# Expert loop of the mixture layer: the second half of the down projection in plain fp32, with a five-piece split ring and its semaphores recounted

A Trainium2 kernel in raw Bass, reviewed for correctness before it was run.

## The reference

~~~python
import math
import jax, jax.numpy as jnp
from jax import lax
import numpy as np
D_MODEL = 1024
BATCH = 1
SEQ = 512
DEPTH = 1
PLE_DIM = 256
ATTN_WIDTH = D_MODEL // 2
DIFF_HEADS = 4
DIFF_HEAD_DIM = ATTN_WIDTH // DIFF_HEADS // 2
CONV_WIDTH = D_MODEL // 2
CONV_KERNEL = 31
N_EXPERTS = 32
TOP_K = 4
EXPERT_FF = D_MODEL
SWIGLU_ALPHA = 1.702
SWIGLU_LIMIT = 7.0
Q_BLOCK = 128
MOE_BLOCK = 128
EPS = 1e-5
IN_COLS = 3 * ATTN_WIDTH + 2 * CONV_WIDTH + 2 * D_MODEL
kernel_name = "hybrid_diffattn_conformer_moe_ple"
def rms_norm(x, g):
    x32 = x.astype(jnp.float32)
    y = x32 * lax.rsqrt(jnp.mean(x32 * x32, axis=-1, keepdims=True) + EPS)
    return (y * g.astype(jnp.float32)).astype(x.dtype)
def layer_norm(x, g, b):
    x32 = x.astype(jnp.float32)
    mu = jnp.mean(x32, axis=-1, keepdims=True)
    xc = x32 - mu
    y = xc * lax.rsqrt(jnp.mean(xc * xc, axis=-1, keepdims=True) + EPS)
    return (y * g.astype(jnp.float32) + b.astype(jnp.float32)).astype(x.dtype)
def diff_attention(q, k, v, lam, lam_init, g_subln):
    B, S, _ = q.shape
    H, d = DIFF_HEADS, DIFF_HEAD_DIM
    q32 = q.reshape(B, S, H, 2, d).astype(jnp.float32)
    k32 = k.reshape(B, S, H, 2, d).astype(jnp.float32)
    v = v.reshape(B, S, H, 2 * d)
    scale = d ** -0.5
    kpos = jnp.arange(S)
    def block(i):
        q0 = i * Q_BLOCK
        qb = lax.dynamic_slice_in_dim(q32, q0, Q_BLOCK, axis=1)
        s = jnp.einsum('bqhcd,bkhcd->bhcqk', qb, k32) * scale
        qpos = q0 + jnp.arange(Q_BLOCK)
        s = jnp.where(qpos[:, None] >= kpos[None, :], s, -jnp.inf)
        pr = jax.nn.softmax(s, axis=-1)
        attn = pr[:, :, 0] - lam * pr[:, :, 1]
        return jnp.einsum('bhqk,bkhe->bqhe', attn.astype(v.dtype), v)
    o = lax.map(block, jnp.arange(S // Q_BLOCK))
    o = jnp.transpose(o, (1, 0, 2, 3, 4)).reshape(B, S, H, 2 * d)
    o = rms_norm(o, g_subln) * (1.0 - lam_init)
    return o.reshape(B, S, H * 2 * d)
def conformer_conv(c, w_dw, b_dw, g_ln, b_ln):
    z = c[..., :CONV_WIDTH] * jax.nn.sigmoid(c[..., CONV_WIDTH:])
    z = lax.conv_general_dilated(
        z, w_dw[:, None, :], window_strides=(1,),
        padding=[(CONV_KERNEL - 1, 0)],
        dimension_numbers=('NWC', 'WIO', 'NWC'),
        feature_group_count=CONV_WIDTH) + b_dw
    z = layer_norm(z, g_ln, b_ln)
    return jax.nn.silu(z)
def moe(u, w_router, b_router, w_gu, b_gu, w_down, b_down):
    B, S, D = u.shape
    N = B * S
    A = N * TOP_K
    xt = u.reshape(N, D)
    logits = (xt @ w_router + b_router).astype(jnp.float32)
    top_val, top_idx = lax.top_k(logits, TOP_K)
    gates = jax.nn.softmax(top_val, axis=-1).astype(xt.dtype)
    e_flat = top_idx.reshape(A)
    order = jnp.argsort(e_flat)
    e_sorted = e_flat[order]
    tok_sorted = order // TOP_K
    g_sorted = gates.reshape(A)[order]
    counts = jnp.bincount(e_flat, length=N_EXPERTS)
    start = jnp.cumsum(counts) - counts
    padded = (counts + MOE_BLOCK - 1) // MOE_BLOCK * MOE_BLOCK
    pend = jnp.cumsum(padded)
    pstart = pend - padded
    pos_sorted = pstart[e_sorted] + (jnp.arange(A) - start[e_sorted])
    n_blocks = -(-A // MOE_BLOCK) + N_EXPERTS
    R = n_blocks * MOE_BLOCK
    row_tok = jnp.zeros((R,), jnp.int32).at[pos_sorted].set(tok_sorted.astype(jnp.int32))
    row_gate = jnp.zeros((R,), xt.dtype).at[pos_sorted].set(g_sorted)
    block_expert = jnp.clip(
        jnp.searchsorted(pend, jnp.arange(n_blocks) * MOE_BLOCK, side='right'),
        0, N_EXPERTS - 1)
    def expert_block(args):
        e, rows = args
        xb = xt[rows]
        gu = xb @ w_gu[e] + b_gu[e]
        gate = jnp.minimum(gu[:, ::2], SWIGLU_LIMIT)
        lin = jnp.clip(gu[:, 1::2], -SWIGLU_LIMIT, SWIGLU_LIMIT)
        glu = gate * jax.nn.sigmoid(gate * SWIGLU_ALPHA)
        return ((lin + 1.0) * glu) @ w_down[e] + b_down[e]
    y = lax.map(expert_block, (block_expert, row_tok.reshape(n_blocks, MOE_BLOCK)))
    y = y.reshape(R, D) * row_gate[:, None]
    out = jnp.zeros((N, D), xt.dtype).at[row_tok].add(y)
    return out.reshape(B, S, D)
def setup_inputs(seed: int = 0) -> dict:
    key = jax.random.key(seed)
    ks = iter(jax.random.split(key, 32))
    def nrm(shape, fan_in):
        return jax.random.normal(next(ks), shape, jnp.float32) * (fan_in ** -0.5)
    def gain(shape):
        return 1.0 + 0.02 * jax.random.normal(next(ks), shape, jnp.float32)
    def small(shape, s=0.02):
        return s * jax.random.normal(next(ks), shape, jnp.float32)
    L, D, E, F = DEPTH, D_MODEL, N_EXPERTS, EXPERT_FF
    return {
        "x": jax.random.normal(next(ks), (BATCH, SEQ, D), jnp.float32),
        "p": jax.random.normal(next(ks), (DEPTH, BATCH, SEQ, PLE_DIM), jnp.float32),
        "g_mix": gain((L, D)),
        "w_in": nrm((L, D, IN_COLS), D),
        "lambda_q1": small((L, DIFF_HEAD_DIM), 0.1),
        "lambda_k1": small((L, DIFF_HEAD_DIM), 0.1),
        "lambda_q2": small((L, DIFF_HEAD_DIM), 0.1),
        "lambda_k2": small((L, DIFF_HEAD_DIM), 0.1),
        "g_subln": gain((L, 2 * DIFF_HEAD_DIM)),
        "w_attn_out": nrm((L, ATTN_WIDTH, D), ATTN_WIDTH),
        "w_dw": nrm((L, CONV_KERNEL, CONV_WIDTH), CONV_KERNEL),
        "b_dw": small((L, CONV_WIDTH)),
        "g_conv_ln": gain((L, CONV_WIDTH)),
        "b_conv_ln": small((L, CONV_WIDTH)),
        "w_conv_out": nrm((L, CONV_WIDTH, D), CONV_WIDTH),
        "w_o": nrm((L, D, D), D),
        "g_ffn": gain((L, D)),
        "w_router": nrm((L, D, E), D),
        "b_router": small((L, E), 0.01),
        "w_gate_up": nrm((L, E, D, 2 * F), D),
        "b_gate_up": small((L, E, 2 * F)),
        "w_down": nrm((L, E, F, D), F),
        "b_down": small((L, E, D)),
        "w_ple": nrm((L, PLE_DIM, D), PLE_DIM),
        "g_ple": gain((L, D)),
        "w_ple_gate": nrm((L, D, D), D),
        "g_final": gain((D,)),
    }
def reference(x, p, g_mix, w_in, lambda_q1, lambda_k1, lambda_q2, lambda_k2, g_subln,
              w_attn_out, w_dw, b_dw, g_conv_ln, b_conv_ln, w_conv_out, w_o, g_ffn,
              w_router, b_router, w_gate_up, b_gate_up, w_down, b_down,
              w_ple, g_ple, w_ple_gate, g_final):
    h = x
    splits = np.cumsum([ATTN_WIDTH, ATTN_WIDTH, ATTN_WIDTH, 2 * CONV_WIDTH, D_MODEL]).tolist()
    for i in range(DEPTH):
        u = rms_norm(h, g_mix[i])
        proj = u @ w_in[i]
        q, k, v, c_in, gate_a, gate_b = jnp.split(proj, splits, axis=-1)
        lam_init = 0.8 - 0.6 * math.exp(-0.3 * i)
        lam = (jnp.exp(jnp.sum(lambda_q1[i] * lambda_k1[i]).astype(jnp.float32))
               - jnp.exp(jnp.sum(lambda_q2[i] * lambda_k2[i]).astype(jnp.float32))
               + lam_init)
        a = diff_attention(q, k, v, lam, lam_init, g_subln[i]) @ w_attn_out[i]
        b = conformer_conv(c_in, w_dw[i], b_dw[i], g_conv_ln[i], b_conv_ln[i]) @ w_conv_out[i]
        m = jax.nn.sigmoid(gate_a) * a + jax.nn.sigmoid(gate_b) * b
        h = h + m @ w_o[i]
        h = h + moe(rms_norm(h, g_ffn[i]), w_router[i], b_router[i],
                    w_gate_up[i], b_gate_up[i], w_down[i], b_down[i])
        h = h + (p[i] @ w_ple[i]) * jax.nn.sigmoid(rms_norm(h, g_ple[i]) @ w_ple_gate[i])
    return rms_norm(h, g_final)
_drawn_inputs = setup_inputs
def setup_inputs(seed=0):
    import zlib
    import numpy as np
    out = dict(_drawn_inputs(seed))
    spreads = {}
    factors = {'b_conv_ln': 3.356,
     'b_gate_up': 6.061,
     'b_down': 6.936,
     'g_ple': 131.88,
     'g_final': 22.187,
     'g_conv_ln': 2.7,
     'g_subln': 2.771}
    for name, (base, spread) in spreads.items():
        noise = np.random.default_rng([zlib.crc32(name.encode()), seed]).standard_normal(out[name].shape)
        drawn = base * np.exp(spread * noise) if base else spread * noise
        out[name] = __import__('jax').numpy.asarray(drawn.astype(out[name].dtype))
    for name, factor in factors.items():
        out[name] = (out[name] * factor).astype(out[name].dtype)
    return out
~~~

## The kernel before

This version passed the check below.

Parts that the change does not touch are left out, as marked.

~~~python
from contextlib import ExitStack
import concourse.bass as bass
from concourse import mybir
F32 = mybir.dt.float32
F32R = mybir.dt.float32r
I32 = mybir.dt.int32
U32 = mybir.dt.uint32
ALU = mybir.AluOpType
ACT = mybir.ActivationFunctionType
AX_X = mybir.AxisListType.X
P = 128
BANK = 512
EPS = 1e-5
NEG = -1e30
SLOTS = 6
BT = P
def trunk_layer(nc, x, p, g_mix, w_in, lambda_q1, lambda_k1, lambda_q2, lambda_k2, g_subln,
                w_attn_out, w_dw, b_dw, g_conv_ln, b_conv_ln, w_conv_out, w_o, g_ffn,
                w_router, b_router, w_gate_up, b_gate_up, w_down, b_down,
                w_ple, g_ple, w_ple_gate, g_final, out):
    S, D = x.shape[1], x.shape[2]
    AW = w_attn_out.shape[1]
    CW = w_conv_out.shape[1]
    PLE = p.shape[3]
    E = w_router.shape[2]
    F = w_down.shape[2]
    TAPS = w_dw.shape[1]
    HD = g_subln.shape[1]
    H = AW // HD
    QD = HD // 2
    TOP = 4
    TB = S // P
    KD = D // P
    FT = F // P
    CT = CW // P
    PAD = TAPS - 1
    ZW = S + PAD + 2
    MAXB = S * TOP // BT + E
    SCALE = float(QD) ** -0.5
    LAM_INIT = 0.2
    ALPHA, LIMIT = 1.702, 7.0
    NB, PW, PC = 6, 1024, 4096 // 1024
    KP = KD // PC
    assert (S, D, AW, CW, E, F, H) == (512, 1024, 512, 512, 32, 1024, 4) and TB == 4
    x_t = x.rearrange("a (t q) d -> q (a t) d", q=P)
    p_t = p.rearrange("l a (t q) d -> q (l a t) d", q=P)
    out_t = out.rearrange("a (t q) d -> q (a t) d", q=P)
    u_rows = nc.dram_tensor("u_rows", (S, D), F32, kind="Internal").ap()
    sum_rows = nc.dram_tensor("sum_rows", (S + BT, D), F32, kind="Internal").ap()
    w_in_v = w_in.rearrange("l (k q) n -> q (l k) n", q=P)
    w_ao_v = w_attn_out.rearrange("l (k q) n -> q (l k) n", q=P)
# ... lines 52 to 62 left out
    at = {name: i for i, (name, _) in enumerate(dense)}
    uses = [len([i for i in range(len(dense)) if i % SLOTS == s]) for s in range(SLOTS)]
    with ExitStack() as ctx:
        def sb(name, shape, dt=F32):
            return ctx.enter_context(nc.sbuf_tensor(name, shape, dt))
        def sem(name):
            return ctx.enter_context(nc.semaphore(name))
        ps = ctx.enter_context(nc.psum_tensor("ps", [P, 8, BANK], F32))
        ring = sb("ring", [P, SLOTS, 4096])
        gB = [sb("gB0", [P, D]), sb("gB1", [P, D])]
        RW = 2048 + CT * ZW + 2048
        with ExitStack() as first_use:
            X, R1, UT, R2, R4 = (first_use.enter_context(nc.sbuf_tensor(name, [P, w], F32)) for name, w in
                          (("X", TB * D),
                           ("R1", 4096),
                           ("UT", KD * S),
                           ("R2", RW),
                           ("R4", 5120)))
        Xr, R1r = sb("Xr", [P, TB * D], F32R), sb("R1r", [P, 4096], F32R)
        UTr, R2r, R4r = sb("UTr", [P, KD * S], F32R), sb("R2r", [P, RW], F32R), sb("R4r", [P, 5120], F32R)
        x_sb = X[:, :].rearrange("p (t d) -> p t d", t=TB)
        o_tok = X[:, 0:2048].rearrange("p (t d) -> p t d", t=TB)
# ... lines 85 to 97 left out
        u_tok = R2[:, 0:4096].rearrange("p (t d) -> p t d", t=TB)
        ex = R4[:, 0:2048].rearrange("p (b c k) -> p b c k", b=2, c=2)
        a_T = R4[:, 2048:3072].rearrange("p (b s) -> p b s", b=2)
        sg = R4[:, 3072:5120].rearrange("p (t s) -> p t s", t=4)
        junk = R4[:, 0:D]
        xg = R4[0:BT, 0:1024]
        b_dn = R4[0:E, 2048:3072]
        y_sb = R4[0:BT, 1024:2048]
        x_hi = R4r[:, 2048:3072]
        x_lo = R4r[:, 3072:4096]
        h_hi = R4r[:, 4096:5120].rearrange("p (k n) -> p k n", k=FT)
        h_lo = Xr[:, 3072:4096].rearrange("p (k n) -> p k n", k=FT)
        bgu = R4[0:2 * E, 3072:5120]
        bgu_parts = R2r[0:2 * E, 4096:6144]
        w_hi = [R2r[:, i * PW:(i + 1) * PW] for i in range(4)] + [R1r[:, i * PW:(i + 1) * PW] for i in range(2)]
        w_lo = [UTr[:, i * PW:(i + 1) * PW] for i in range(4)] + [R1r[:, i * PW:(i + 1) * PW] for i in (2, 3)]
        gate_b, lin_b, sig_b, lg_b, h_tok = (X[:, 512 * i:512 * (i + 1)].rearrange("p (b n) -> p b n", b=2)
                                             for i in range(5))
        q0 = C0
        def rt(n):
            nonlocal q0
            q0 += n
            return R2[:, q0 - n:q0]
        lg = rt(TB * E).rearrange("p (t e) -> p t e", t=TB)
        eq = rt(TB * TOP * E).rearrange("p (t k e) -> p t k e", t=TB, k=TOP)
# ... lines 123 to 151 left out
        orr = sb("orr", [P, TB, H])
        epsc = sb("epsc", [P, 2])
        lam2 = sb("lam2", [P, 2])
        lame = sb("lame", [P, 2])
# ... lines 156 to 165 left out
        ge = sb("ge", [P, TB, TOP])
        gs = sb("gs", [P, TB])
        gr = sb("gr", [P, TB])
        gate = sb("gate", [P, TB, TOP])
# ... lines 170 to 259 left out
        scattered = sem("scattered")
        cols_ready = sem("cols_ready")
        from_ready = sem("from_ready")
        to_ready = sem("to_ready")
        x_turned = sem("x_turned")
        x_hi_ready = sem("x_hi_ready")
        hi_ready = sem("hi_ready")
        lo_ready = sem("lo_ready")
        piece_used = sem("piece_used")
        bgu_in = sem("bgu_in")
        bgu_hi = sem("bgu_hi")
        bgu_split = sem("bgu_split")
        sel_ready = sem("sel_ready")
        x_split = sem("x_split")
        h_turned = sem("h_turned")
        h_hi_ready = sem("h_hi_ready")
        h_split = sem("h_split")
        gu_done = sem("gu_done")
        gu_read = sem("gu_read")
        gate_ready = sem("gate_ready")
        sig_ready = sem("sig_ready")
        h_ready = sem("h_ready")
        dve_block = sem("dve_block")
        down_done = sem("down_done")
        y_ready = sem("y_ready")
        y_free = sem("y_free")
        passed = {"pe": sem("pe_passed"), "pool": sem("pool_passed")}
        h2_in = sem("h2_in")
        pg = sem("pg")
        pg_sig = sem("pg_sig")
        h3_half = sem("h3_half")
        out_ready = sem("out_ready")
        out_stored = sem("out_stored")
        SMALL = 11 * 16
# ... lines 294 to 296 left out
        block = ctx.enter_context(nc.Block())
        def slot_of(name):
            return ring[:, at[name] % SLOTS, :]
        def flat(dst, k):
            return dst.rearrange("p (k n) -> p k n", k=k)
        w_ple_sb = flat(ring[:, 2, 0:2048], PLE // P)
        p_sb = flat(ring[:, 2, 2048:3072], TB)
        pT = flat(ring[:, 2, 3072:4096], PLE // P)
        GUC = 4
        NPB = SLOTS * PC
        assert NPB % NB == 0
        w_gu_v = w_gate_up.rearrange("l e (k q) n -> q (l e) k n", q=P)
        w_dn_v = w_down.rearrange("l e (k q) n -> q (l e) k n", q=P)
        def expert_chunk(e, c):
            if c < GUC:
                return w_gu_v[:, bass.ds(e, 1), :, c * 512:(c + 1) * 512].rearrange("q e k n -> q (e k) n")
            c -= GUC
            return w_dn_v[:, bass.ds(e, 1), c * 4:(c + 1) * 4, :].rearrange("q e k n -> q (e k) n")
        def chunk_slot(c):
            return flat(ring[:, c, :], 8 if c < GUC else 4)
        @block.sync
        def _(sp):
            def load(dst, src):
                sp.dma_start(dst, src).then_inc(small_in, 16)
            for t in range(TB):
                sp.dma_start(x_sb[:, t, :], x_t[:, t, :]).then_inc(x_in[t], 16)
            for i, (name, src) in enumerate(dense):
                if i >= SLOTS:
                    sp.wait_ge(*multiplied[dense[i - SLOTS][0]])
                k = src.shape[1]
                n = k * src.shape[2]
                sp.dma_start(flat(slot_of(name)[:, 0:n], k), src).then_inc(ring_in[i % SLOTS], 16)
                if i == 0:
                    load(R1[0:TAPS, 0:512], w_dw.rearrange("l j c -> (l j) c"))
# ... lines 331 to 338 left out
                if name == "v":
                    sp.dma_start(gB[1][:, :], g_ffn.to_broadcast([P, D])).then_inc(gains_in[1], 16)
                if name == "wo1":
                    sp.wait_ge(branch, KD)
                    sp.dma_start(x_sb, x_t).then_inc(x_again, 16)
            for c in (1, 2, 3, 4, 5, 0):
                lies = max(i for i in range(len(dense)) if i % SLOTS == c)
                sp.wait_ge(*multiplied[dense[lies][0]])
                sp.dma_start(chunk_slot(c), expert_chunk(0, c)).then_inc(ring_in[c], 16)
            sp.wait_ge(tables, 1)
            with sp.Fori(1, E) as e:
                first = sp.value_load(starti[0:1, bass.ds(e, 1)], min_val=1, max_val=MAXB - 1)
                for c in range(SLOTS):
                    sp.wait_ge(lo_ready, first * NPB + (c + 1) * PC)
                    sp.dma_start(chunk_slot(c), expert_chunk(e, c)).then_inc(ring_in[c], 16)
            total = sp.value_load(starti[0:1, E:E + 1], min_val=1, max_val=MAXB - 1)
            for c in range(2):
                sp.wait_ge(lo_ready, total * NPB + (c + 1) * PC)
                sp.dma_start(flat(ring[:, c, :], KD), cols(w_pg_v, c)).then_inc(ring_in[c], 16)
            sp.wait_ge(lo_ready, total * NPB + 3 * PC)
            sp.dma_start(w_ple_sb, w_ple_v).then_inc(p_in, 16)
            sp.dma_start(p_sb, p_t).then_inc(p_in, 16)
            sp.wait_ge(y_free, total + 2)
            sp.dma_start(x_sb, sum_rows[0:S, :].rearrange("(t q) d -> q t d", q=P)).then_inc(h2_in, 16)
            for t in range(TB):
                sp.wait_ge(out_ready, t + 1)
                sp.dma_start(out_t[:, t, :], u_tok[:, t, :]).then_inc(out_stored, 16)
            sp.wait_ge(out_stored, 16 * TB)
        @block.gpsimd
        def _(pool):
# ... lines 369 to 388 left out
            nc.gpsimd.iota(spare[:, :], pattern=[[0, 1]], base=S, channel_multiplier=1,
                           allow_small_or_imprecise_dtypes=True).then_inc(consts, 1)
            nc.gpsimd.memset(epsc[:, 0:1], EPS).then_inc(consts, 1)
            nc.gpsimd.memset(epsc[:, 1:2], EPS / (1.0 - LAM_INIT) ** 2).then_inc(consts, 1)
            nc.gpsimd.memset(z[:, :, 0:PAD], 0.0).then_inc(zpad0, 1)
            pool.wait_ge(normed, 2 * TB)
# ... lines 395 to 402 left out
            pool.wait_ge(tables, 1)
            total = pool.value_load(starti[0:1, E:E + 1], min_val=1, max_val=MAXB - 1)
            link(nc.gpsimd.tensor_copy(from_c[:, :], from_tab[:, 0:1]))
            nc.gpsimd.indirect_dma_start(out=xg, out_offset=None, in_=u_rows[:, :],
# ... lines 407 to 412 left out
            with pool.Fori(0, total) as b:
# ... lines 414 to 423 left out
                nc.gpsimd.tensor_copy(to_c[:, :], to_tab[:, bass.ds(b, 1)]).then_inc(to_ready, 1)
                pool.wait_ge(gu_done, b * GUC + GUC)
                nc.gpsimd.tensor_copy(sel_c[:, :], sel_tab[:, bass.ds(b + 1, 1)].to_broadcast([2 * E, P]))\
                    .then_inc(sel_ready, 1)
# ... lines 428 to 435 left out
                nc.gpsimd.sem_inc(y_free, 1)
            pool.wait_ge(gathered, (total + 1) * 16)
        @block.scalar
        def _(act):
# ... lines 440 to 455 left out
            for t in range(TB):
                for h in range(2):
                    act.wait_ge(turned, 2 * t + h + 1)
                    nc.scalar.activation(uT[:, 4 * h:4 * h + 4, t * P:(t + 1) * P],
                                         ps[:, 4 + (2 * t + h) % 4, :].rearrange("p (k s) -> p k s", k=4),
                                         ACT.Copy).then_inc(turned_out, 1)
            act.wait_ge(zpad0, 1)
            for i in range(20):
# ... lines 464 to 490 left out
            def turned_a(i):
                w = (i % TB + 1) * P
                act.wait_ge(a_turned, i + 1)
                if i >= 2:
                    act.wait_ge(pv, i - 1)
                nc.scalar.activation(a_T[:, i % 2, 0:w], ps[:, i % 2, 0:w], ACT.Copy).then_inc(a_out, 1)
            def results(i):
                h, t = i // TB, i % TB
                act.wait_ge(pv, i + 1)
                nc.scalar.activation(o_tok[:, t, h * HD:(h + 1) * HD], ps[:, 2, (i % 4) * P:(i % 4 + 1) * P],
                                     ACT.Copy).then_inc(o_cp, 1)
                act.wait_ge(o_cp, i + 1)
                nc.scalar.activation(ps[:, 2, (i % 4) * P:(i % 4 + 1) * P],
                                     o_tok[:, t, h * HD:(h + 1) * HD],
                                     ACT.Square, accum_out=oss[:, t, h:h + 1]).then_inc(o_sq, 1)
            NI = H * TB
# ... lines 507 to 527 left out
            for h in range(H):
                act.wait_ge(o_turned, h + 1)
                nc.scalar.activation(o_T[:, h, :], ps[:, h, :], ACT.Copy).then_inc(o_out, 1)
            for k in range(KD):
                b = 4 * ((k + 1) % 2)
# ... lines 533 to 535 left out
                for c in range(2):
                    nc.scalar.activation(ex[:, k % 2, c, :], ps[:, b + c, :], ACT.Sigmoid)\
                        .then_inc(gates_sig, 1)
            act.wait_ge(m_ready, KD)
# ... lines 540 to 543 left out
            for t in range(TB):
                act.wait_ge(h1_half, 2 * t + 2)
                link(nc.scalar.activation(junk, x_sb[:, t, :], ACT.Square, accum_out=ss[:, t:t + 1]))
                nc.scalar.activation(rs[:, t:t + 1], ss[:, t:t + 1], ACT.Sqrt, bias=epsc[:, 0:1],
                                     scale=1.0 / D).then_inc(roots, 1)
                for h in range(2):
                    act.wait_ge(turned, 8 + 2 * t + h + 1)
                    nc.scalar.activation(uT[:, 4 * h:4 * h + 4, t * P:(t + 1) * P],
                                         ps[:, 4 + (2 * t + h) % 4, :].rearrange("p (k s) -> p k s", k=4),
                                         ACT.Copy).then_inc(turned_out, 1)
            act.dma_start(gB[0][:, :], g_ple.to_broadcast([P, D])).then_inc(gains_in[0], 16)
            act.wait_ge(normed, 2 * TB)
# ... lines 556 to 558 left out
            act.wait_ge(gd_turned, 1)
            nc.scalar.activation(gdT, ps[0:E, 6, :], ACT.Copy).then_inc(gdT_out, 1)
            act.wait_ge(tables, 1)
            act.wait_ge(bgu_in, 32)
            nc.scalar.activation(bgu_parts, bgu, ACT.Copy).then_inc(bgu_hi, 1)
            def results_out(b, more=0):
                act.wait_ge(cols_ready, b + 1)
                act.wait_ge(y_free, b + 1)
                act.wait_ge(down_done, b + 1)
                for h in range(2):
                    nc.scalar.activation(y_sb[:, h * 512:(h + 1) * 512], ps[0:BT, 6 + h, :], ACT.Copy,
                                         scale=gate_c[:, 0:1]).then_inc(y_ready, 1)
            with act.Fori(0, E) as e:
                first = act.value_load(starti[0:1, bass.ds(e, 1)], min_val=0, max_val=MAXB - 1)
                end = act.value_load(starti[0:1, bass.ds(e + 1, 1)], min_val=1, max_val=MAXB - 1)
                with act.Fori(first, end) as b:
                    def hi(p):
                        c = p // PC
                        if p % PC == 0:
                            act.wait_ge(ring_in[c], (e + (uses[c] + 1)) * 16)
                        act.wait_ge(piece_used, b * NPB + (p + 1))
                        nc.scalar.activation(w_hi[p % NB], ring[:, c, p % PC * PW:(p % PC + 1) * PW], ACT.Copy)\
                            .then_inc(hi_ready, 1)
                    def h_hi_out(c):
                        act.wait_ge(h_turned, b * GUC + (c + 3))
                        nc.scalar.activation(h_hi[:, 2 * c:2 * c + 2, :],
                                             ps[:, 2 + c % 2, 0:2 * BT].rearrange("p (k n) -> p k n", k=2),
                                             ACT.Copy).then_inc(h_hi_ready, 1)
                    act.wait_ge(x_turned, b + 1)
                    nc.scalar.activation(x_hi, ps[:, 4:6, :].rearrange("p a n -> p (a n)"), ACT.Copy)\
                        .then_inc(x_hi_ready, 1)
                    for p in range(NB):
                        hi(p)
                    results_out(b)
                    for c in range(GUC):
                        hi(PC * c + NB)
                        hi(PC * c + NB + 1)
                        if c >= 2:
                            h_hi_out(c - 2)
                        hi(PC * c + NB + 2)
                        act.wait_ge(gate_ready, b * GUC + c + 1)
                        nc.scalar.activation(sig_b[:, c % 2], gate_b[:, c % 2], ACT.Sigmoid, scale=ALPHA)\
                            .then_inc(sig_ready, 1)
                        hi(PC * c + NB + 3)
                    h_hi_out(GUC - 2)
                    h_hi_out(GUC - 1)
                    for p in range(PC * GUC + NB, NPB):
                        hi(p)
            total = act.value_load(starti[0:1, E:E + 1], min_val=1, max_val=MAXB - 1)
            results_out(total)
            for k in range(PLE // P):
                act.wait_ge(ptr, k + 1)
                nc.scalar.activation(pT[:, k, :], ps[:, 2 + k, :], ACT.Copy).then_inc(pT_out, 1)
            for i in range(2 * TB):
                act.wait_ge(ple_mm, i + 1)
                nc.scalar.activation(pple[:, i // 2, (i % 2) * 512:(i % 2 + 1) * 512], ps[:, i % 2, :],
                                     ACT.Copy).then_inc(ple_out, 1)
            act.wait_ge(h2_in, 16)
            act.wait_ge(x_turned, total + 1)
            for t in range(TB):
                link(nc.scalar.activation(junk, x_sb[:, t, :], ACT.Square, accum_out=ss[:, t:t + 1]))
            nc.scalar.activation(rs[:, :], ss[:, :], ACT.Sqrt, bias=epsc[:, 0:1], scale=1.0 / D)\
                .then_inc(roots, 1)
            for t in range(TB):
                for h in range(2):
                    act.wait_ge(turned, 16 + 2 * t + h + 1)
                    nc.scalar.activation(uT[:, 4 * h:4 * h + 4, t * P:(t + 1) * P],
                                         ps[:, 4 + (2 * t + h) % 4, :].rearrange("p (k s) -> p k s", k=4),
                                         ACT.Copy).then_inc(turned_out, 1)
            for i in range(2 * TB):
                act.wait_ge(pg, i + 1)
                if i >= 4:
                    act.wait_ge(h3_half, i - 3)
                nc.scalar.activation(sg[:, i % 4, :], ps[:, i % 4, :], ACT.Sigmoid).then_inc(pg_sig, 1)
            for t in range(TB):
                act.wait_ge(h3_half, 2 * t + 2)
                link(nc.scalar.activation(junk, x_sb[:, t, :], ACT.Square, accum_out=ss[:, t:t + 1]))
                nc.scalar.activation(rs[:, t:t + 1], ss[:, t:t + 1], ACT.Sqrt, bias=epsc[:, 0:1],
                                     scale=1.0 / D).then_inc(roots, 1)
        @block.vector
        def _(dve):
# ... lines 640 to 699 left out
            NI = H * TB
# ... lines 701 to 830 left out
            link(nc.vector.scalar_tensor_tensor(tabf[:, 1, :], inval, spare[:, 0:1], tabf[:, 0, :],
                                                ALU.mult, ALU.add))
            link(nc.vector.tensor_copy(from_tab[:, :], tabf[:, 0, :]))
            nc.vector.tensor_copy(to_tab[:, :], tabf[:, 1, :]).then_inc(tables, 1)
            for i in range(4, 2 * TB):
                base(i)
            dve.wait_ge(tables, 1)
            nc.vector.sem_inc(gu_read, 2)
            nc.vector.sem_inc(lo_ready, NPB)
            nc.vector.sem_inc(h_split, 2)
            dve.wait_ge(bgu_hi, 1)
            nc.vector.tensor_tensor(bgu_parts[E:2 * E, :], bgu[E:2 * E, :], bgu_parts[E:2 * E, :].bitcast(F32),
                                    ALU.subtract).then_inc(bgu_split, 1)
            total = dve.value_load(starti[0:1, E:E + 1], min_val=1, max_val=MAXB - 1)
            with dve.Fori(0, total) as b:
                def lo(p):
                    c = p // PC
                    dve.wait_ge(hi_ready, b * NPB + (p + 1))
                    nc.vector.tensor_tensor(w_lo[p % NB], ring[:, c, p % PC * PW:(p % PC + 1) * PW],
                                            w_hi[p % NB].bitcast(F32), ALU.subtract).then_inc(lo_ready, 1)
                def h_lo_out(c):
                    dve.wait_ge(h_hi_ready, b * GUC + (c + 1))
                    nc.vector.tensor_tensor(h_lo[:, 2 * c:2 * c + 2, :],
                                            ps[:, 2 + c % 2, 0:2 * BT].rearrange("p (k n) -> p k n", k=2),
                                            h_hi[:, 2 * c:2 * c + 2, :].bitcast(F32), ALU.subtract)\
                        .then_inc(h_split, 1)
                lo(0)
                dve.wait_ge(x_hi_ready, b + 1)
                dve.wait_ge(bgu_split, 1)
                nc.vector.tensor_tensor(x_lo, ps[:, 4:6, :].rearrange("p a n -> p (a n)"), x_hi.bitcast(F32),
                                        ALU.subtract).then_inc(x_split, 1)
                for p in range(1, NB):
                    lo(p)
                dve.wait_ge(sum_stored, 32)
                for c in range(GUC):
                    o = c % 2
                    lo(PC * c + NB)
                    lo(PC * c + NB + 1)
                    if c >= 2:
                        h_lo_out(c - 2)
                    lo(PC * c + NB + 2)
                    dve.wait_ge(gu_done, b * GUC + (c + 1))
                    g2 = ps[0:BT, c % 2, :].rearrange("p (n g) -> p g n", g=2)
                    nc.vector.tensor_scalar(gate_b[:, o], g2[:, 0, :], LIMIT, None, ALU.min)\
                        .then_inc(gate_ready, 1)
                    nc.vector.tensor_scalar(lin_b[:, o], g2[:, 1, :], LIMIT, -LIMIT, ALU.min, ALU.max)\
                        .then_inc(gu_read, 1)
                    dve.wait_ge(gate_ready, b * GUC + c + 1)
                    dve.wait_ge(gu_read, b * GUC + (c + 3))
                    nc.vector.scalar_tensor_tensor(lg_b[:, o], lin_b[:, o], 1.0, gate_b[:, o],
                                                   ALU.add, ALU.mult).then_inc(dve_block, 1)
                    dve.wait_ge(dve_block, b * GUC + (c + 1))
                    dve.wait_ge(sig_ready, b * GUC + (c + 1))
                    dve.wait_ge(h_turned, b * GUC + (c + 1))
                    nc.vector.tensor_tensor(h_tok[:, o], lg_b[:, o], sig_b[:, o], ALU.mult)\
                        .then_inc(h_ready, 1)
                    lo(PC * c + NB + 3)
                h_lo_out(GUC - 2)
                h_lo_out(GUC - 1)
                for p in range(PC * GUC + NB, NPB):
                    lo(p)
            dve.wait_ge(roots, 1 + TB + 1)
            dve.wait_ge(gains_in[0], 32)
            link(nc.vector.reciprocal(rr[:, :], rs[:, :]))
            norm(x_sb, u_tok, gB[0])
            dve.wait_ge(gains_in[1], 32)
            for i in range(2 * TB):
                t = i // 2
                sl = slice((i % 2) * 512, (i % 2 + 1) * 512)
                dve.wait_ge(pg_sig, i + 1)
# ... lines 901 to 905 left out
            for t in range(TB):
# ... lines 907 to 909 left out
                nc.vector.scalar_tensor_tensor(u_tok[:, t, :], x_sb[:, t, :], rr[:, t:t + 1], gB[1][:, :],
                                               ALU.mult, ALU.mult).then_inc(out_ready, 1)
        @block.tensor
        def _(pe):
            def mm(o, a, b, start, stop, **kw):
                return nc.tensor.matmul(o, a, b, start=start, stop=stop, **kw)
            def arrived(name):
                i = at[name]
                pe.wait_ge(ring_in[i % SLOTS], 16 * (i // SLOTS + 1))
            def turn_rows(src, i):
                t, h = i // 2, i % 2
                for k in range(4):
                    last = nc.tensor.transpose(ps[:, 4 + i % 4, k * P:(k + 1) * P],
                                               src[:, t, (4 * h + k) * P:(4 * h + k + 1) * P], ident[:, :])
                last.then_inc(turned, 1)
            def weights(name, k):
                n = 8 if k == KD else k
                return flat(slot_of(name)[:, 0:n * (4096 // n)], n)
            pe.wait_ge(consts, 9)
# ... lines 929 to 935 left out
            for i in range(20):
                if i == 4:
                    pe.wait_ge(small_in, SMALL)
                    for t in range(CT):
                        last = nc.tensor.transpose(ps[:, 4, t * (TAPS + 3):(t + 1) * (TAPS + 3)],
                                                   vecs[:, t * P:(t + 1) * P], ident[0:TAPS + 3, 0:TAPS + 3])
                    last.then_inc(setup_tr, 1)
# ... lines 943 to 956 left out
            NI = H * TB
# ... lines 958 to 1060 left out
            for t in range(TB):
                for j in range(KD):
                    last = mm(ps[:, 0, t * E:(t + 1) * E], uT[:, j, t * P:(t + 1) * P], w_rt[:, j, :],
                              j == 0, j == KD - 1)
            last.then_inc(logits, 1)
            pe.wait_ge(mask_ready, 1)
            for t in range(TB):
                for a in range(t):
                    mm(ps[:, 1, t * E:(t + 1) * E], ones[:, :], mask[:, a, :], a == 0, False)
                mm(ps[:, 1, t * E:(t + 1) * E], before[:, :], mask[:, t, :], t == 0, True)
            for a in range(TB):
                last = mm(ps[:, 1, TB * E:(TB + 1) * E], ones[:, :], mask[:, a, :], a == 0, a == TB - 1)
            last.then_inc(counts, 1)
            pe.wait_ge(gd_ready, 1)
            for t in range(TB):
                last = nc.tensor.transpose(ps[0:E, 6, t * P:(t + 1) * P], gdense[:, t, :], ident[:, :])
            last.then_inc(gd_turned, 1)
            pe.wait_ge(gdT_out, 1)
            pe.wait_ge(bdn_in, 16)
            def b_down_sum(i):
                t, h = i // 2, i % 2
                mm(ps[:, 2 + i % 4, :], gdT[:, t * P:(t + 1) * P], b_dn[:, h * 512:(h + 1) * 512], True, True)\
                    .then_inc(bdn, 1)
            for i in range(4):
# ... lines 1085 to 1087 left out
            for i in range(TB * TOP):
                t, k = i // TOP, i % TOP
                last = mm(tab, oh_j[:, t, k, :], oh_r[:, t, k, :, :].rearrange("p a b -> p (a b)"),
                          i == 0, i == TB * TOP - 1)
            last.then_inc(table, 1)
# ... lines 1093 to 1095 left out
            pe.wait_ge(tables, 1)
            pe.wait_ge(base_ready, 2 * TB)
            def turn_x():
                for k in range(KD):
                    last = nc.tensor.transpose(ps[:, 4 + k // 4, (k % 4) * BT:(k % 4 + 1) * BT],
                                               xg[:, k * P:(k + 1) * P], ident[:, :])
                last.then_inc(x_turned, 1)
            nc.tensor.sem_inc(piece_used, NB)
            nc.tensor.sem_inc(h_turned, 2)
            nc.tensor.sem_inc(down_done, 1)
            pe.wait_ge(gathered, 16)
            turn_x()
            pe.wait_ge(bgu_split, 1)
            x_hi3 = x_hi.rearrange("p (k n) -> p k n", k=KD)
            x_lo3 = x_lo.rearrange("p (k n) -> p k n", k=KD)
            total = pe.value_load(starti[0:1, E:E + 1], min_val=1, max_val=MAXB - 1)
            with pe.Fori(0, total) as b:
                def turn_h(c):
                    pe.wait_ge(h_ready, b * GUC + (c + 1))
                    pe.wait_ge(h_split, b * GUC + (c + 1))
                    nc.tensor.sem_inc(passed["pe"], 1)
                    for k in range(2):
                        last = nc.tensor.transpose(ps[:, 2 + c % 2, k * BT:(k + 1) * BT],
                                                   h_tok[:, c % 2, k * P:(k + 1) * P], ident[:, :])
                    last.then_inc(h_turned, 1)
                for c in range(GUC):
                    o = ps[:, c % 2, :]
                    for p in range(PC * c, PC * (c + 1)):
                        pe.wait_ge(lo_ready, b * NPB + (p + 1 + NPB))
                        if p == 0:
                            pe.wait_ge(x_split, b + 1)
                        if p % PC == 0:
                            pe.wait_ge(gu_read, b * GUC + (c + 1))
                        for j in range(KP):
                            k = p % PC * KP + j
                            js = slice(j * 512, (j + 1) * 512)
                            mm(o, x_hi3[:, k, :], w_hi[p % NB][:, js], k == 0, False)
                            mm(o, x_lo3[:, k, :], w_hi[p % NB][:, js], False, False)
                            last = mm(o, x_hi3[:, k, :], w_lo[p % NB][:, js], False, False)
                        last.then_inc(piece_used, 1)
                    if c == 0:
                        pe.wait_ge(sel_ready, b + 1)
                    mm(o, sel_c[:, :], bgu_parts[:, c * 512:(c + 1) * 512], False, True).then_inc(gu_done, 1)
                    if c >= 1:
                        turn_h(c - 1)
                def down(i):
                    p = GUC * PC + i
                    pe.wait_ge(lo_ready, b * NPB + (p + 1 + NPB))
                    if i % 2 == 0:
                        pe.wait_ge(h_split, b * GUC + (i // 2 + 3))
                    if i == 0:
                        pe.wait_ge(y_ready, b * 2 + 2)
                    for k in range(2):
                        ks = slice(k * BANK, (k + 1) * BANK)
                        o = ps[:, 6 + k, :]
                        mm(o, h_hi[:, i, :], w_hi[p % NB][:, ks], i == 0, False)
                        mm(o, h_lo[:, i, :], w_hi[p % NB][:, ks], False, False)
                        last = mm(o, h_hi[:, i, :], w_lo[p % NB][:, ks], False, i == FT - 1)
                    last.then_inc(piece_used, 1)
                    if i == FT - 1:
                        pe.wait_ge(piece_used, b * NPB + (NPB + NB))
                        nc.tensor.sem_inc(down_done, 1)
                for i in range(FT):
                    down(i)
                    if i == 1:
                        turn_h(GUC - 1)
                        pe.wait_ge(gathered, (b + 2) * 16)
                        nc.tensor.sem_inc(passed["pe"], 1)
                        turn_x()
            pe.wait_ge(p_in, 32)
            pe.wait_ge(h_split, total * GUC + 2)
            nc.tensor.sem_inc(passed["pe"], 1)
            for k in range(PLE // P):
                for t in range(TB):
                    last = nc.tensor.transpose(ps[:, 2 + k, t * P:(t + 1) * P], p_sb[:, t, k * P:(k + 1) * P],
                                               ident[:, :])
                last.then_inc(ptr, 1)
            pe.wait_ge(pT_out, 2)
            for i in range(2 * TB):
                t, h = i // 2, i % 2
                if i >= 2:
                    pe.wait_ge(ple_out, i - 1)
                for k in range(PLE // P):
                    last = mm(ps[:, h, :], pT[:, k, t * P:(t + 1) * P], w_ple_sb[:, k, h * 512:(h + 1) * 512],
                              k == 0, k == PLE // P - 1)
                last.then_inc(ple_mm, 1)
# ... lines 1182 to 1189 left out
            for i in range(2 * TB):
                t, h = i // 2, i % 2
                if i < 2:
                    pe.wait_ge(ring_in[h], 16 * (uses[h] + E + 1))
                if i >= 4:
                    pe.wait_ge(pg_sig, i - 3)
                w = flat(ring[:, h, :], KD)
                for j in range(KD):
                    last = mm(ps[:, i % 4, :], uT[:, j, t * P:(t + 1) * P], w[:, j, :], j == 0, j == KD - 1)
                last.then_inc(pg, 1)
_INS = ["x", "p", "g_mix", "w_in", "lambda_q1", "lambda_k1", "lambda_q2", "lambda_k2", "g_subln",
# ... lines 1201 to 1203 left out
def kernel(**inputs):
    import numpy as np
    import concourse.bacc as bacc
    from concourse.bass_utils import run_bass_kernel_spmd
    nc = bacc.Bacc("TRN2", target_bir_lowering=False, num_devices=1)
    arrays, args = {}, []
    for name in _INS:
        a = np.ascontiguousarray(inputs[name])
        arrays[f"in_{name}"] = a
        args.append(nc.dram_tensor(f"in_{name}", a.shape, mybir.dt.from_np(a.dtype), kind="ExternalInput").ap())
    out = nc.dram_tensor("out_rows", inputs["x"].shape, F32, kind="ExternalOutput").ap()
# ... lines 1215 to 1218 left out
~~~

## The change

The expert loop splits every weight piece into a float32r high part on ScalarE and a low part on VectorE. This version leaves the last ring slot, which holds the second half of `w_down`, unsplit. TensorE multiplies it as plain fp32 straight from the ring against an fp32 copy `hT` of the upper half of the hidden activations. That takes four pieces per block off the two splitting engines and shortens the split ring to five pieces. The counters `hT_ready`, `down_in` and `down_done` take over the ordering that the split pieces used to give, and a small early Sigmoid is issued at the head of each block.

~~~diff
--- before.py
+++ after.py
@@ -38,9 +38,9 @@
     MAXB = S * TOP // BT + E
     SCALE = float(QD) ** -0.5
     LAM_INIT = 0.2
     ALPHA, LIMIT = 1.702, 7.0
-    NB, PW, PC = 6, 1024, 4096 // 1024
+    NB, PW, PC = 5, 1024, 4096 // 1024
     KP = KD // PC
     assert (S, D, AW, CW, E, F, H) == (512, 1024, 512, 512, 32, 1024, 4) and TB == 4
     x_t = x.rearrange("a (t q) d -> q (a t) d", q=P)
     p_t = p.rearrange("l a (t q) d -> q (l a t) d", q=P)
@@ -104,14 +104,15 @@
         b_dn = R4[0:E, 2048:3072]
         y_sb = R4[0:BT, 1024:2048]
         x_hi = R4r[:, 2048:3072]
         x_lo = R4r[:, 3072:4096]
-        h_hi = R4r[:, 4096:5120].rearrange("p (k n) -> p k n", k=FT)
-        h_lo = Xr[:, 3072:4096].rearrange("p (k n) -> p k n", k=FT)
+        h_hi = R4r[:, 4096:4608].rearrange("p (k n) -> p k n", k=FT // 2)
+        h_lo = Xr[:, 3072:3584].rearrange("p (k n) -> p k n", k=FT // 2)
+        hT = R4[:, 4608:5120].rearrange("p (k n) -> p k n", k=FT // 2)
         bgu = R4[0:2 * E, 3072:5120]
         bgu_parts = R2r[0:2 * E, 4096:6144]
-        w_hi = [R2r[:, i * PW:(i + 1) * PW] for i in range(4)] + [R1r[:, i * PW:(i + 1) * PW] for i in range(2)]
-        w_lo = [UTr[:, i * PW:(i + 1) * PW] for i in range(4)] + [R1r[:, i * PW:(i + 1) * PW] for i in (2, 3)]
+        w_hi = [R2r[:, i * PW:(i + 1) * PW] for i in range(4)] + [R1r[:, 0:PW]]
+        w_lo = [UTr[:, i * PW:(i + 1) * PW] for i in range(4)] + [R1r[:, PW:2 * PW]]
         gate_b, lin_b, sig_b, lg_b, h_tok = (X[:, 512 * i:512 * (i + 1)].rearrange("p (b n) -> p b n", b=2)
                                              for i in range(5))
         q0 = C0
         def rt(n):
@@ -265,8 +266,11 @@
         x_hi_ready = sem("x_hi_ready")
         hi_ready = sem("hi_ready")
         lo_ready = sem("lo_ready")
         piece_used = sem("piece_used")
+        down_in = sem("down_in")
+        down_done = sem("down_done")
+        hT_ready = sem("hT_ready")
         bgu_in = sem("bgu_in")
         bgu_hi = sem("bgu_hi")
         bgu_split = sem("bgu_split")
         sel_ready = sem("sel_ready")
@@ -279,9 +283,8 @@
         gate_ready = sem("gate_ready")
         sig_ready = sem("sig_ready")
         h_ready = sem("h_ready")
         dve_block = sem("dve_block")
-        down_done = sem("down_done")
         y_ready = sem("y_ready")
         y_free = sem("y_free")
         passed = {"pe": sem("pe_passed"), "pool": sem("pool_passed")}
         h2_in = sem("h2_in")
@@ -302,9 +305,9 @@
         w_ple_sb = flat(ring[:, 2, 0:2048], PLE // P)
         p_sb = flat(ring[:, 2, 2048:3072], TB)
         pT = flat(ring[:, 2, 3072:4096], PLE // P)
         GUC = 4
-        NPB = SLOTS * PC
+        NPB = (SLOTS - 1) * PC
         assert NPB % NB == 0
         w_gu_v = w_gate_up.rearrange("l e (k q) n -> q (l e) k n", q=P)
         w_dn_v = w_down.rearrange("l e (k q) n -> q (l e) k n", q=P)
         def expert_chunk(e, c):
@@ -348,9 +351,12 @@
             sp.wait_ge(tables, 1)
             with sp.Fori(1, E) as e:
                 first = sp.value_load(starti[0:1, bass.ds(e, 1)], min_val=1, max_val=MAXB - 1)
                 for c in range(SLOTS):
-                    sp.wait_ge(lo_ready, first * NPB + (c + 1) * PC)
+                    if c < SLOTS - 1:
+                        sp.wait_ge(lo_ready, first * NPB + (c + 1) * PC)
+                    else:
+                        sp.wait_ge(down_done, first)
                     sp.dma_start(chunk_slot(c), expert_chunk(e, c)).then_inc(ring_in[c], 16)
             total = sp.value_load(starti[0:1, E:E + 1], min_val=1, max_val=MAXB - 1)
             for c in range(2):
                 sp.wait_ge(lo_ready, total * NPB + (c + 1) * PC)
@@ -578,33 +584,38 @@
                             act.wait_ge(ring_in[c], (e + (uses[c] + 1)) * 16)
                         act.wait_ge(piece_used, b * NPB + (p + 1))
                         nc.scalar.activation(w_hi[p % NB], ring[:, c, p % PC * PW:(p % PC + 1) * PW], ACT.Copy)\
                             .then_inc(hi_ready, 1)
-                    def h_hi_out(c):
+                    def h_out(c):
                         act.wait_ge(h_turned, b * GUC + (c + 3))
-                        nc.scalar.activation(h_hi[:, 2 * c:2 * c + 2, :],
+                        out, ready = (h_hi, h_hi_ready) if c < 2 else (hT, hT_ready)
+                        nc.scalar.activation(out[:, 2 * (c % 2):2 * (c % 2) + 2, :],
                                              ps[:, 2 + c % 2, 0:2 * BT].rearrange("p (k n) -> p k n", k=2),
-                                             ACT.Copy).then_inc(h_hi_ready, 1)
+                                             ACT.Copy).then_inc(ready, 1)
+                    nc.scalar.activation(gs[:, 1:2], epsc[:, 0:1], ACT.Sigmoid)
                     act.wait_ge(x_turned, b + 1)
                     nc.scalar.activation(x_hi, ps[:, 4:6, :].rearrange("p a n -> p (a n)"), ACT.Copy)\
                         .then_inc(x_hi_ready, 1)
                     for p in range(NB):
                         hi(p)
                     results_out(b)
                     for c in range(GUC):
-                        hi(PC * c + NB)
-                        hi(PC * c + NB + 1)
+                        p = PC * c + NB
+                        hi(p)
+                        hi(p + 1)
                         if c >= 2:
-                            h_hi_out(c - 2)
-                        hi(PC * c + NB + 2)
+                            h_out(c - 2)
+                        if p + 2 < NPB:
+                            hi(p + 2)
                         act.wait_ge(gate_ready, b * GUC + c + 1)
                         nc.scalar.activation(sig_b[:, c % 2], gate_b[:, c % 2], ACT.Sigmoid, scale=ALPHA)\
                             .then_inc(sig_ready, 1)
-                        hi(PC * c + NB + 3)
-                    h_hi_out(GUC - 2)
-                    h_hi_out(GUC - 1)
-                    for p in range(PC * GUC + NB, NPB):
-                        hi(p)
+                        if p + 3 < NPB:
+                            hi(p + 3)
+                    h_out(GUC - 2)
+                    h_out(GUC - 1)
+                    act.wait_ge(ring_in[SLOTS - 1], (e + (uses[SLOTS - 1] + 1)) * 16)
+                    nc.scalar.sem_inc(down_in, 1)
             total = act.value_load(starti[0:1, E:E + 1], min_val=1, max_val=MAXB - 1)
             results_out(total)
             for k in range(PLE // P):
                 act.wait_ge(ptr, k + 1)
@@ -836,9 +847,8 @@
                 base(i)
             dve.wait_ge(tables, 1)
             nc.vector.sem_inc(gu_read, 2)
             nc.vector.sem_inc(lo_ready, NPB)
-            nc.vector.sem_inc(h_split, 2)
             dve.wait_ge(bgu_hi, 1)
             nc.vector.tensor_tensor(bgu_parts[E:2 * E, :], bgu[E:2 * E, :], bgu_parts[E:2 * E, :].bitcast(F32),
                                     ALU.subtract).then_inc(bgu_split, 1)
             total = dve.value_load(starti[0:1, E:E + 1], min_val=1, max_val=MAXB - 1)
@@ -848,9 +858,9 @@
                     dve.wait_ge(hi_ready, b * NPB + (p + 1))
                     nc.vector.tensor_tensor(w_lo[p % NB], ring[:, c, p % PC * PW:(p % PC + 1) * PW],
                                             w_hi[p % NB].bitcast(F32), ALU.subtract).then_inc(lo_ready, 1)
                 def h_lo_out(c):
-                    dve.wait_ge(h_hi_ready, b * GUC + (c + 1))
+                    dve.wait_ge(h_hi_ready, b * 2 + (c + 1))
                     nc.vector.tensor_tensor(h_lo[:, 2 * c:2 * c + 2, :],
                                             ps[:, 2 + c % 2, 0:2 * BT].rearrange("p (k n) -> p k n", k=2),
                                             h_hi[:, 2 * c:2 * c + 2, :].bitcast(F32), ALU.subtract)\
                         .then_inc(h_split, 1)
@@ -863,13 +873,15 @@
                     lo(p)
                 dve.wait_ge(sum_stored, 32)
                 for c in range(GUC):
                     o = c % 2
-                    lo(PC * c + NB)
-                    lo(PC * c + NB + 1)
+                    p = PC * c + NB
+                    lo(p)
+                    lo(p + 1)
                     if c >= 2:
                         h_lo_out(c - 2)
-                    lo(PC * c + NB + 2)
+                    if p + 3 < NPB:
+                        lo(p + 2)
                     dve.wait_ge(gu_done, b * GUC + (c + 1))
                     g2 = ps[0:BT, c % 2, :].rearrange("p (n g) -> p g n", g=2)
                     nc.vector.tensor_scalar(gate_b[:, o], g2[:, 0, :], LIMIT, None, ALU.min)\
                         .then_inc(gate_ready, 1)
@@ -883,13 +895,9 @@
                     dve.wait_ge(sig_ready, b * GUC + (c + 1))
                     dve.wait_ge(h_turned, b * GUC + (c + 1))
                     nc.vector.tensor_tensor(h_tok[:, o], lg_b[:, o], sig_b[:, o], ALU.mult)\
                         .then_inc(h_ready, 1)
-                    lo(PC * c + NB + 3)
-                h_lo_out(GUC - 2)
-                h_lo_out(GUC - 1)
-                for p in range(PC * GUC + NB, NPB):
-                    lo(p)
+                    lo(p + 3 if p + 3 < NPB else p + 2)
             dve.wait_ge(roots, 1 + TB + 1)
             dve.wait_ge(gains_in[0], 32)
             link(nc.vector.reciprocal(rr[:, :], rs[:, :]))
             norm(x_sb, u_tok, gB[0])
@@ -1101,8 +1109,9 @@
                                                xg[:, k * P:(k + 1) * P], ident[:, :])
                 last.then_inc(x_turned, 1)
             nc.tensor.sem_inc(piece_used, NB)
             nc.tensor.sem_inc(h_turned, 2)
+            nc.tensor.sem_inc(hT_ready, 2)
             nc.tensor.sem_inc(down_done, 1)
             pe.wait_ge(gathered, 16)
             turn_x()
             pe.wait_ge(bgu_split, 1)
@@ -1111,9 +1120,12 @@
             total = pe.value_load(starti[0:1, E:E + 1], min_val=1, max_val=MAXB - 1)
             with pe.Fori(0, total) as b:
                 def turn_h(c):
                     pe.wait_ge(h_ready, b * GUC + (c + 1))
-                    pe.wait_ge(h_split, b * GUC + (c + 1))
+                    if c < 2:
+                        pe.wait_ge(hT_ready, b * 2 + (c + 1))
+                    else:
+                        pe.wait_ge(h_split, b * 2 + (c - 1))
                     nc.tensor.sem_inc(passed["pe"], 1)
                     for k in range(2):
                         last = nc.tensor.transpose(ps[:, 2 + c % 2, k * BT:(k + 1) * BT],
                                                    h_tok[:, c % 2, k * P:(k + 1) * P], ident[:, :])
@@ -1139,32 +1151,42 @@
                     if c >= 1:
                         turn_h(c - 1)
                 def down(i):
                     p = GUC * PC + i
-                    pe.wait_ge(lo_ready, b * NPB + (p + 1 + NPB))
-                    if i % 2 == 0:
-                        pe.wait_ge(h_split, b * GUC + (i // 2 + 3))
+                    if i < FT // 2:
+                        pe.wait_ge(lo_ready, b * NPB + (p + 1 + NPB))
+                        if i % 2 == 0:
+                            pe.wait_ge(h_split, b * 2 + (i // 2 + 1))
+                    else:
+                        if i == FT // 2:
+                            pe.wait_ge(down_in, b + 1)
+                        if i % 2 == 0:
+                            pe.wait_ge(hT_ready, b * 2 + (i // 2 + 1))
                     if i == 0:
                         pe.wait_ge(y_ready, b * 2 + 2)
                     for k in range(2):
                         ks = slice(k * BANK, (k + 1) * BANK)
                         o = ps[:, 6 + k, :]
-                        mm(o, h_hi[:, i, :], w_hi[p % NB][:, ks], i == 0, False)
-                        mm(o, h_lo[:, i, :], w_hi[p % NB][:, ks], False, False)
-                        last = mm(o, h_hi[:, i, :], w_lo[p % NB][:, ks], False, i == FT - 1)
-                    last.then_inc(piece_used, 1)
+                        if i < FT // 2:
+                            mm(o, h_hi[:, i, :], w_hi[p % NB][:, ks], i == 0, False)
+                            mm(o, h_lo[:, i, :], w_hi[p % NB][:, ks], False, False)
+                            last = mm(o, h_hi[:, i, :], w_lo[p % NB][:, ks], False, False)
+                        else:
+                            last = mm(o, hT[:, i - FT // 2, :], chunk_slot(SLOTS - 1)[:, i - FT // 2, ks],
+                                      False, i == FT - 1)
+                    if i < FT // 2:
+                        last.then_inc(piece_used, 1)
                     if i == FT - 1:
-                        pe.wait_ge(piece_used, b * NPB + (NPB + NB))
-                        nc.tensor.sem_inc(down_done, 1)
+                        last.then_inc(down_done, 1)
                 for i in range(FT):
                     down(i)
                     if i == 1:
                         turn_h(GUC - 1)
                         pe.wait_ge(gathered, (b + 2) * 16)
                         nc.tensor.sem_inc(passed["pe"], 1)
                         turn_x()
             pe.wait_ge(p_in, 32)
-            pe.wait_ge(h_split, total * GUC + 2)
+            pe.wait_ge(hT_ready, total * 2 + 2)
             nc.tensor.sem_inc(passed["pe"], 1)
             for k in range(PLE // P):
                 for t in range(TB):
                     last = nc.tensor.transpose(ps[:, 2 + k, t * P:(t + 1) * P], p_sb[:, t, k * P:(k + 1) * P],
~~~

## The check

The check is the build for the chip, then a run in the instruction-level simulator with its race detector on. The run must end, and the outputs must be finite and agree with the reference within bounds. The ways it can end:

A. it passes
B. a data race: two accesses to the same memory (SBUF, PSUM or DRAM) that nothing orders, a PSUM bank conflict among them
C. a semaphore race: a wait that different increments can meet, or an increment or clear that is not ordered with a wait and can change what the wait sees
D. deadlock or hang: instructions wait on each other for ever, whether the build finds the cycle, the simulator stops, or the run times out
E. NaN or inf turns up in an output or on the way
F. wrong values: finite, but they differ from the reference by more than the check allows
G. a read of memory that was never written or still holds another tile's data, or an access out of bounds
H. the build refuses the kernel: no space, an operand or instruction that the hardware rules do not allow, or a check of the builder such as low-precision accumulation
I. the chip stops the program with an error

## The review, before the run

**Reload of ring slot 5: least trusted.** The slot is written by SP's DMA of `expert_chunk(e, 5)`. It is now read directly by TensorE, in `down(4)` to `down(7)`, through `chunk_slot(SLOTS - 1)[:, i - FT // 2, ks]`. The only new guard on the overwrite is `sp.wait_ge(down_done, first)`.

`down_done` starts with `nc.tensor.sem_inc(down_done, 1)` and gains one per block, so its value is 1 + finished blocks. `results_out(b)` confirms this: it needs blocks 0..b-1 finished and waits for `b + 1`. The previous expert's last block is `first - 1`, so a safe overwrite needs `first` finished blocks, a value of `first + 1`. The wait asks for one less and lets block `first - 1` still be running.

Other waits do not close the gap. SP has already passed slot 4's wait, `lo_ready >= first*20 + 20`. Less the initial 20, that means `lo(19)` of block `first - 1` is done. But `down(3)` of that block itself waits for `lo(19)`, and `down(4)` to `down(7)` come after it.

Take expert 1 with `first = 1`. `down_done >= 1` holds before block 0 starts. SP issues the DMA into slot 5 when `lo_ready` reaches 40, just as `down(3)` of block 0 becomes eligible.

TensorE's `down_in` does not help. ScalarE raises it after `ring_in[5]` reaches the old expert's count, not the new one's. So the DMA write and the fp32 matmul reads are unordered, and this recurs for every later expert. In the old kernel `lo_ready` sufficed for slot 5, because VectorE and ScalarE were the slot's last readers.

**Slots 0 to 4.** The wait `first*NPB + (c+1)*PC` with 20 initial increments means that chunk `c` of block `first - 1` has been split. TensorE reads only the copies. Safe.

**Split ring.** `NPB = 20`, `NB = 5`, and 20 % 5 = 0. ScalarE issues pieces 0–4, then 5–8, 9–12, 13–16, 17–19. VectorE issues the same 20, with `lo(19)` last. `piece_used` starts at 5 and gains 16 + 4 per block, so `hi(g)` waits for piece g-5. Correct.

**Hidden-state PSUM banks 2 and 3.** `turn_h(0)` and `turn_h(1)` wait on `hT_ready` (2 initial, 2 per block), so the previous block's `h_out(2)` and `h_out(3)` have read the banks. `turn_h(2)` and `turn_h(3)` wait for this block's `h_split` 1 and 2. Correct.

**Down waits.** `h_split` is required at 2b+1 and 2b+2, `hT_ready` at 2b+3 and 2b+4. Each matches its producer. The exit wait `hT_ready >= total*2 + 2` frees the banks.

**Deadlock.** Within a block, ScalarE reaches `hi(19)` once piece 14 is used. Chunk 3 uses pieces 12–15, whose low parts are issued before VectorE waits for chunk 3's `gu_done`. `down_in` follows `turn_h(3)`, which precedes `down(4)`. No cycle.

**Aliases.** `hT` covers columns 4608:5120 of `R4`, which `bgu` also uses. The loop starts after TensorE's `bgu_split` wait, and `hT` is written only after `h_turned`, so this is ordered. `h_hi`, `h_lo` and `hT` are overwritten only after transposes that follow the previous block's downs.

**Early Sigmoid.** It writes `gs[:, 1:2]`, which appears to be routing scratch, after ScalarE has waited for `tables`. Safe on the lines shown.

**Shapes, dtypes, numerics.** `hT` is [128, 4, 128] and the slot is [128, 4, 1024]. Both operands of the new matmul are fp32, in the same PSUM group as the earlier products; the final product carries the stop. Nothing is lost in precision. SBUF use does not grow.

Wrong values could also follow if new weights land early, but the unordered access is the earlier report.

Chances: A 4, B 86, C 2, D 2, E 0, F 4, G 1, H 1, I 0.
Forecast: B.

## The result

The version failed with a data race.

~~~text
RaceCondition: Single-core race (core 0)
WRITE(ring) without proper synchronization with prior op READ(ring) which is PE instruction #843, but this WRITE is only synchronized with PE instructions through #806. The current op is SDMA packets on HWDGE queue of SP (qSPDynamicHW) engines 0,1,2,3,4,5,6,7,8,9,10,11,12,13,14,15 (#41 on engine 0).
Prior Instruction I-2970 :  PE Matmult wait:S[hT_ready]>=R[PE_tmp_2967] out=[dt.float32@ps_set+3072:[[4096, 128], [1, 512]]] in=[dt.float32@ring_set+20480:[[24576, 128], [1, 512]], dt.float32@R4_set+4608:[[5120, 128], [1, 128]]] start_tensor_calc=False stop_tensor_calc=False tile_size=(128, 128) tile_position=(0, 0) 
Current Instruction I-168 :  SP DMACopy out=[dt.float32@ring_set+20480:[[24576, 128], [1024, 4], [1, 1024]], R64[SP_bcreg0_lo:SP_bcreg0_hi]] in=[dt.float32@in_w_down_set:R[SP_tmp_166][[1024, 128], [131072, 4], [1, 1024]], R64[SP_bcreg0_lo:SP_bcreg0_hi]] queue=qSPDynamicHW mode=Copy oob_is_err=True cce_op=AluOpType.bypass single_packet=False ant_dge_precooked=True  update:S[ring_in5]+=16
~~~

## The repair

A later version passed the same check. Against the failing version:

~~~diff
--- before.py
+++ after.py
@@ -349,19 +349,19 @@
                 sp.wait_ge(*multiplied[dense[lies][0]])
                 sp.dma_start(chunk_slot(c), expert_chunk(0, c)).then_inc(ring_in[c], 16)
             sp.wait_ge(tables, 1)
             with sp.Fori(1, E) as e:
                 first = sp.value_load(starti[0:1, bass.ds(e, 1)], min_val=1, max_val=MAXB - 1)
                 for c in range(SLOTS):
                     if c < SLOTS - 1:
                         sp.wait_ge(lo_ready, first * NPB + (c + 1) * PC)
                     else:
-                        sp.wait_ge(down_done, first)
+                        sp.wait_ge(down_done, first + 1)
                     sp.dma_start(chunk_slot(c), expert_chunk(e, c)).then_inc(ring_in[c], 16)
             total = sp.value_load(starti[0:1, E:E + 1], min_val=1, max_val=MAXB - 1)
             for c in range(2):
                 sp.wait_ge(lo_ready, total * NPB + (c + 1) * PC)
                 sp.dma_start(flat(ring[:, c, :], KD), cols(w_pg_v, c)).then_inc(ring_in[c], 16)
             sp.wait_ge(lo_ready, total * NPB + 3 * PC)
             sp.dma_start(w_ple_sb, w_ple_v).then_inc(p_in, 16)
             sp.dma_start(p_sb, p_t).then_inc(p_in, 16)
             sp.wait_ge(y_free, total + 2)
~~~

## Why

The fault is the guard on reloading ring slot 5. SP issues `expert_chunk(e, 5)` after `sp.wait_ge(down_done, first)`, where `first` is the new expert's first block. The last block that uses the old contents is `first - 1`.

`down_done` gets one increment before the loop, `nc.tensor.sem_inc(down_done, 1)`, and one more at the end of each block, on the last matmul of `down(7)`. Its value is therefore 1 plus the number of finished blocks. When block `first - 1` has finished, it is `first + 1`. The value `first` is already there when blocks 0 to `first - 2` are done, so it holds throughout block `first - 1`.

The old guard, `lo_ready >= first * NPB + (c + 1) * PC`, carried the same one-block bias. For the last slot it came to `(first + 1) * NPB`. The replacement kept `first` and lost the one. The old guard also sufficed because VectorE and ScalarE were the slot's last readers in the expert loop. The change makes TensorE a direct reader through `chunk_slot(SLOTS - 1)[:, i - FT // 2, ks]`.

The message fits exactly. The write goes to `ring_set+20480`, which is 5 × 4096, the start of slot 5, and its source is `in_w_down`. The read is a matmul with `ring_set+20480`, `R4_set+4608` (`hT[:, 0, :]`) and output `ps_set+3072` (bank 6). That is the first matmul of `down(4)`.

The gap between #806 and #843 can be counted too. SP's latest real ordering comes from slot 4's `lo_ready` wait, which needs `lo(19)` of block `first - 1`. VectorE issues `lo(19)` after its wait for the `gu_done` of chunk 3, so SP is ordered after TensorE's bias matmul of that chunk.

From there TensorE executes these instructions:
- `turn_h(2)`: 2 transposes
- `down(0)` and `down(1)`: 12 matmuls
- `turn_h(3)`: 2 transposes
- `turn_x`: 8 transposes
- `down(2)` and `down(3)`: 12 matmuls

That makes 36, so the first matmul of `down(4)` is the 37th, and 843 − 806 = 37. The fit assumes that the tool's index counts matmuls and transposes only. On that count the `down_done` wait added no ordering beyond what slot 4's wait already gave.

TensorE's wait on `down_in` does not help. ScalarE raises that counter once the old expert's data has arrived. It protects the read from being too early, not from the next overwrite.

The repair is one line, `sp.wait_ge(down_done, first + 1)`. SP now waits until block `first - 1` has run its last matmul. The Trainium skill's page "TensorE: Matmul & The Clock Gate" says that matmuls complete in program order, so the one increment covers all eight fp32 reads of the slot. This is a cure, not a way of quieting the checker: the missing edge from reader to overwriter now exists. The repaired version passed, so the remaining changes (the five-piece ring, `hT_ready`, `h_split` recounted, the early Sigmoid) need no correction under this check.

The evidence does not show whether the simulated outputs would have been wrong, since the run stopped at the race.

## On a chip

By the code, results on a chip could be harmed: SP may start overwriting slot 5 while TensorE still has `down(4)` to `down(7)` to run, so part of a block could be multiplied by the next expert's `w_down`, giving wrong values without an error. The Trainium skill's page "Trainium Architecture — The Big Picture" says that engines run in parallel and synchronise only through semaphores; whether the DMA would in fact land early enough was not run.

## The review in hindsight

The review named the faulty line and the letter. The deciding step was to write the counter as a formula, "1 + finished blocks", and set it against the overwrite's need of `first + 1`. It confirmed the bias at another wait on the same counter, `b + 1` in `results_out(b)`. It then checked whether another wait closed the gap, by following slot 4's `lo_ready` to `lo(19)` and placing `down(4)` to `down(7)` after it, and it ruled out `down_in`.

One point could be sharper. It describes the DMA as issued "just as `down(3)` of block 0 becomes eligible". That is true of `down(3)`'s own `lo_ready` wait, but TensorE may be much further back: VectorE's order proves only that chunk 3's bias matmul is done. The tool's #806 matches that point, 37 instructions before the read. The race window is thus wider than the wording suggests; the conclusion stands.

## What to carry to other kernels

When a change gives a buffer a new last reader, find every overwrite of that buffer and make it wait on a counter that the new reader raises when its last read completes. Write that counter as its initial increments plus its increments per trip, and compare the value after the last reading trip with the number in the wait. When a wait moves to another counter, recount its number from the new counter's own initial increments; another wait on the same counter is a ready cross-check. A semaphore that says the data has arrived orders the read after the load, not the next load after the read.
